# A change to a kernel

A Trainium2 kernel in raw Bass. Each change is traced through the code before it is run; then its result is given, and at the end why.

## The inputs

From the reference program:

~~~python
D_MODEL = 1024
BATCH = 1
SEQ = 512
DEPTH = 1
MIX_WIDTH = D_MODEL
DA_HEADS = 4
DA_QK_DIM = 64
DA_V_DIM = 2 * DA_QK_DIM
DA_WIDTH = DA_HEADS * DA_V_DIM
RET_HEADS = 4
RET_QK_DIM = 64
RET_V_DIM = 2 * RET_QK_DIM
RET_WIDTH = RET_HEADS * RET_V_DIM
Q_BLOCK = 128
RET_CHUNK = 128
EPS = 1e-6
DA_Q_COLS = DA_HEADS * 2 * DA_QK_DIM
DA_K_COLS = DA_HEADS * 2 * DA_QK_DIM
DA_V_COLS = DA_WIDTH
DA_G_COLS = DA_WIDTH
RET_Q_COLS = RET_HEADS * RET_QK_DIM
RET_K_COLS = RET_HEADS * RET_QK_DIM
RET_V_COLS = RET_WIDTH
RET_G_COLS = RET_WIDTH
IN_WIDTH = DA_Q_COLS + DA_K_COLS + DA_V_COLS + DA_G_COLS + RET_Q_COLS + RET_K_COLS + RET_V_COLS + RET_G_COLS
CONV_WIDTH = D_MODEL
CONV_K = 3
N_Q_HEADS = 16
N_KV_HEADS = 4
HEAD_DIM = 64
ATTN_WIDTH = N_Q_HEADS * HEAD_DIM
KV_WIDTH = N_KV_HEADS * HEAD_DIM
WINDOW = 128
BLOCK = 128
N_BRANCHES = 2
NEG_INF = -1e30
IN_COLS = sum(IN_SIZES)
SPLIT_POINTS = tuple(int(c) for c in np.cumsum(IN_SIZES)[:-1])
_drawn_inputs = setup_inputs
def setup_inputs(seed=0):
    out = dict(first_inputs(seed))
    for name, value in second_inputs(seed + 1).items():
        if name != "x":
            out[name + "_2"] = value
    return out
def setup_inputs(seed=0):
    import zlib
    import numpy as np
    out = dict(_drawn_inputs(seed))
    spreads = {}
    factors = {'norm_w': 3.102,
     'q_norm_w': 8.0,
     'k_norm_w': 8.0,
     'lambda_q1': 64.0,
     'lambda_q2': 3.71,
     'lambda_k2': 5.695,
     'subln_w': 8.0,
     'q_norm_g_2': 39.417,
     'k_norm_g_2': 33.595,
     'sinks_2': 64.0,
     'gate_b_2': 64.0,
     'norm_g_2': 3.589}
    for name, (base, spread) in spreads.items():
        noise = np.random.default_rng([zlib.crc32(name.encode()), seed]).standard_normal(out[name].shape)
        drawn = base * np.exp(spread * noise) if base else spread * noise
        out[name] = __import__('jax').numpy.asarray(drawn.astype(out[name].dtype))
    for name, factor in factors.items():
        out[name] = (out[name] * factor).astype(out[name].dtype)
    return out
~~~

## The kernel

This version passes the check below. Parts that the changes do not touch are left out, as marked.

~~~python
from contextlib import ExitStack
import concourse.bass as bass
from concourse import mybir
F32 = mybir.dt.float32
F32R = mybir.dt.float32r
I32 = mybir.dt.int32
ALU = mybir.AluOpType
ACT = mybir.ActivationFunctionType
AXX = mybir.AxisListType.X
P = 128
S = 512
ST = S // P
D = 1024
KC = D // P
EPS = 1e-6
LAMBDA_INIT = 0.8 - 0.6
HD = 64
QK_SCALE = HD ** -0.5
DA_HEADS = 4
RET_HEADS = 4
KV_HEADS = 4
GROUP = 4
TAB = (2 * ST - 1) * P
CENTRE = (ST - 1) * P
BIG = 1e30
R_GATE = 3 * KC
R_KW = R_GATE + 2 * KC
ROWS = R_KW + 5
SLOTS = 4
SPLIT_AHEAD = 2
RSQRT_SEED = 0x5F3759DF
NAT, TRA = "natural", "transposed"
(U_K, U_Q, U_V, U_RQK, U_RV, U_GA, U_GR, U_O0, U_O1, U_KV, U_Q20, U_Q21, U_Z0, U_Z1) = range(14)
U_CONV = 14
U_GATE_A = U_CONV + KC
U_GATE_B = U_GATE_A + KC // 2
U_OUT = U_GATE_B + KC // 2
UNITS = U_OUT + 2
PIECES = 4 * UNITS
# ... lines 40 to 58 left out
UNIT = [unit_columns(u) for u in range(UNITS)]
NATURAL_BEFORE = [sum(UNIT[v][0] == NAT for v in range(u)) for u in range(UNITS)]
DA_STEPS = DA_HEADS * ST
WIN_STEPS = ST * KV_HEADS
DA_FIRST = 4 * U_RQK
RET_FIRST = DA_STEPS + 6
WIN_FIRST = 4 * U_Z0 + 5
XS_HOOKS = (9, 10, 11, 12, 13, 14, 20, 21)
TURNS = [("KT", U_Q, 0), ("QT", U_V, 0), ("KT2", U_Q20, 0), ("QT2", U_Q21, 0), ("QT2", U_Z0, 4)]
def steps_after(n, half):
    out = []
    i = 2 * n + half
    if 0 <= i < 4:
        out.append(("XT", 4 + i))
    i = 2 * (n - 4 * U_O1 - 1) + half
    if 0 <= i < 4:
        out.append(("XT", KC + i))
    i = 2 * (n - 4 * U_KV) + half - 1
    if 0 <= i < 4:
        out.append(("XT", KC + 4 + i))
    for b, unit in enumerate((U_K, U_KV)):
        i = 2 * (n - 4 * unit) + half
        if i == 4:
            out.append(("RS_X", b))
        if i == 6:
            out.append(("RS_ROW", b))
    if (n, half) == (2, 1):
        out.append(("ROWS", 0))
    i = 2 * (n - 4 * U_GA) + half
    if 2 <= i < 2 + 2 * KC and i % 2 == 0:
        out.append(("GATE", i // 2 - 1))
    for kind, unit, first in TURNS:
        j = 2 * (n - 4 * unit) + half - (4 if kind == "QT" else 3)
        if 0 <= j < 4:
            out.append((kind, first + j))
    i = 2 * (n - 4 * U_KV) + half
    if i in XS_HOOKS:
        out.append(("XS", XS_HOOKS.index(i)))
    if (n, half) == (3, 0):
        out.append(("DECAYS", 0))
    g = 2 * (n - DA_FIRST) + half
    if 3 <= g < DA_STEPS + 3:
        out.append(("AV", g - 3))
    if 2 <= g < DA_STEPS + 2:
        out.append(("TW", g - 2))
    if 0 <= g < DA_STEPS:
        out.append(("S", g))
# ... lines 106 to 117 left out
    h, odd = divmod(g - RET_FIRST, 2)
    if not odd:
        if 0 <= h < RET_HEADS:
            out += [("KV", h), ("RS", h)]
        if 1 <= h < RET_HEADS + 1:
            out.append(("RA", h - 1))
    finals = {20: 0, 21: 1, 23: 2, 25: 3, 27: 4, 29: 5, 31: 6, 34: 7}
    if g in finals:
        out.append(("F", finals[g]))
    if odd and 1 <= h < RET_HEADS + 1:
        out.append(("RB", h - 1))
    k, phase = divmod(2 * (n - WIN_FIRST) + half, 3)
    if phase == 0:
# ... lines 131 to 145 left out
def tiles_wait(n, half):
    k, phase = divmod(2 * (n - WIN_FIRST) + half, 3)
    return half == 1 and 0 <= k < WIN_STEPS + 2 and phase in (0, 1)
STEPS = {(n, half): steps_after(n, half) for n in range(PIECES) for half in range(2)}
BANK_T_USERS = ("KT", "QT", "TW", "F", "KT2", "QT2", "TP")
T_USE = {}
# ... lines 152 to 156 left out
def tiles_done(n, half):
    u, q = divmod(n, 4)
    if UNIT[u][0] == TRA:
        return [(u, q)] if half == 1 else []
    return [(u, 2 * half), (u, 2 * half + 1)] if q == 3 else []
def build(nc, a):
    with ExitStack() as ctx:
        def sb(name, shape, dt=F32, stack=ctx):
            return stack.enter_context(nc.sbuf_tensor(name, shape, dt))
        def sem(name):
            return ctx.enter_context(nc.semaphore(name))
# ... lines 168 to 174 left out
        ident = sb("ident", [P, P])
        mask = sb("mask", [P, 2 * P])
        own = sb("own", [P, P])
        cols = sb("cols", [P, ROWS])
        norm_cols = sb("norm_cols", [P, 2 * KC])
        qws = sb("qws", [P, 1]); q2ws = sb("q2ws", [P, 1]); sub_s = sb("sub_s", [P, 1])
        lam_s = sb("lam_s", [P, 2]); lam_e = sb("lam_e", [P, 2]); neg_lam = sb("neg_lam", [P, 1])
        lam_j = sb("lam_j", [P, HD])
        dec = sb("dec", [P, 8]); dec_a = sb("dec_a", [P, 8]); dec_e = sb("dec_e", [P, 8])
# ... lines 184 to 198 left out
        kw, qw, k2w, q2w, sub_w = (cols[:, r:r + 1] for r in range(R_KW, ROWS))
        start = ExitStack()
        x_in = sb("x_in", [P, ST, D], stack=start)
        sq_x = sb("sq_x", [P, ST, D], stack=start)
        norm_rows = sb("norm_rows", [2 * KC, P], stack=start)
        rows = sb("rows", [ROWS, P], stack=start); lam_v = sb("lam_v", [P, 4, HD], stack=start)
# ... lines 205 to 216 left out
        prob = sb("prob", [P, 2, 2, S], stack=one)
# ... lines 218 to 221 left out
        sq = sb("sq", [P, S], stack=one)
# ... lines 223 to 236 left out
        stage = prob[:].rearrange("p a b s -> p (a b) s")
# ... lines 238 to 270 left out
        def q2(h):
            if h < 8:
                return q2_stack[:, h, :].rearrange("p (s q) -> p s q", s=ST)
            return (yc_hi if h < 12 else yc_lo)[:, 2:2 + ST, (h % 4) * P:(h % 4 + 1) * P]
        def halves(c):
            return (slice(0, HD), slice(HD, P))[::1 - 2 * c]
        stage2 = prob2[:].rearrange("p a b s -> p (a b s)").rearrange("p (t s) -> p t s", t=4)
        proj = ctx.enter_context(nc.psum_tensor("proj", [P, SLOTS, S], F32))
        score = ctx.enter_context(nc.psum_tensor("score", [P, 2, S], F32))
        bank_t = ctx.enter_context(nc.psum_tensor("bank_t", [P, S], F32))
        bank_o = ctx.enter_context(nc.psum_tensor("bank_o", [P, S], F32))
        def o2_heads(rows_, odd):
            return bank_o[rows_, :].rearrange("p (c odd q) -> p c odd q", c=2, odd=2)[:, :, odd, :]
        x_landed = [sem(f"x_landed{s}") for s in range(ST)]
        x_again = sem("x_again")
        norms_landed = sem("norms_landed"); norms_turned = sem("norms_turned"); norms_ready = sem("norms_ready")
        params = sem("params")
        rows_turned = sem("rows_turned")
        raw_landed = [sem(f"raw_landed{i}") for i in range(SLOTS)]
        hi_done = sem("hi_done")
        w_split = sem("w_split")
        piece_done = sem("piece_done")
        natural_done = sem("natural_done")
        evacuated = [sem(f"evacuated{b}") for b in range(SLOTS)]
        xt_done = sem("xt_done")
        xt_hi_done = sem("xt_hi_done")
        xt_split = sem("xt_split")
# ... lines 298 to 300 left out
        rs_done = sem("rs_done")
        diag_done = sem("diag_done"); rs_turned = sem("rs_turned"); rs_row_done = sem("rs_row_done")
        xt_scaled = sem("xt_scaled")
        dec_abs = sem("dec_abs"); dec_exp = sem("dec_exp")
        lam_sum = sem("lam_sum"); lam_exp = sem("lam_exp")
        weights_ready = sem("weights_ready")
# ... lines 307 to 333 left out
        def wait_tile(eng, u, j):
            if UNIT[u][0] == NAT and j < 3:
                eng.wait_ge(natural_done, 3 * NATURAL_BEFORE[u] + j + 1)
            else:
                eng.wait_ge(piece_done, 4 * u + j + 1)
        def wait_evacuated(eng, u, j):
            eng.wait_ge(evacuated[j], u + 1)
        def bank(u, j):
            return proj[:, j, :]
        turn_banks = [bank_t, bank_o]
        xt_banks = [score[:, 0, :], score[:, 1, :], bank_o[:], bank_t[:]]
        N_PARAMS = 18
        block = ctx.enter_context(nc.Block())
        @block.sync
        def _(sp):
            def load_piece(n):
                u, q = divmod(n, 4)
                kind, cols = UNIT[u]
                if kind == NAT:
                    w, c = cols[0]
                    src = a[w][0, 256 * q:256 * q + 256, c:c + 512].rearrange("(k p) c -> p k c", p=P)
                    dst = w_raw[:, n % SLOTS, :].rearrange("p (k c) -> p k c", k=2)
                else:
                    w, c = cols[q]
                    src = a[w][0, :, c:c + P].rearrange("(k p) c -> p k c", p=P)
                    dst = w_raw[:, n % SLOTS, :].rearrange("p (k c) -> p k c", k=KC)
                sp.dma_start(dst, src).then_inc(raw_landed[n % SLOTS], 16)
            for s in range(ST):
                sp.dma_start(x_in[:, s, :], a["x"][0, s * P:(s + 1) * P, :]).then_inc(x_landed[s], 16)
                if s == 1:
                    load_piece(0)
            def load_parameters():
                sp.dma_start(rows[0:R_GATE, :], a["conv_w_2"][0].rearrange("k (t p) -> (k t) p", p=P)).then_inc(params, 16)
                sp.dma_start(rows[R_GATE:R_KW, :], a["gate_b_2"].rearrange("o (t p) -> (o t) p", p=P)).then_inc(params, 16)
                for i, w in enumerate(("k_norm_w", "q_norm_w", "k_norm_g_2", "q_norm_g_2")):
                    for h in range(2):
                        sp.dma_start(rows[R_KW + i:R_KW + i + 1, h * HD:(h + 1) * HD], a[w]).then_inc(params, 16)
                sp.dma_start(rows[ROWS - 1:ROWS, :], a["subln_w"]).then_inc(params, 16)
                for i, w in enumerate(("lambda_q1", "lambda_q2", "lambda_k1", "lambda_k2")):
                    sp.dma_start(lam_v[:, i, :], a[w][0, :].partition_broadcast(P)).then_inc(params, 16)
                for i, w in enumerate(("ret_decay_fwd", "ret_decay_bwd")):
                    sp.dma_start(dec[:, 4 * i:4 * i + 4], a[w][0, :].partition_broadcast(P)).then_inc(params, 16)
                sp.dma_start(sink[:], a["sinks_2"][0, :].partition_broadcast(P)).then_inc(params, 16)
            for n in range(1, PIECES):
                if n == SLOTS:
                    load_parameters()
                if n >= SLOTS:
                    sp.wait_ge(piece_done, n - SLOTS + 1)
                load_piece(n)
            for h in range(2):
                for s in range(ST):
                    wait_evacuated(sp, U_OUT + h, s)
                    sp.dma_start(a["out"][0, s * P:(s + 1) * P, h * 512:(h + 1) * 512],
                                 x1[:, s, h * 512:(h + 1) * 512]).then_inc(out_written, 16)
            sp.wait_ge(out_written, 16 * 2 * ST)
        @block.gpsimd
        def _(pool):
            pool.memset(ident[:], 0.0).then_inc(pool_chain, 1)
            pool.wait_ge(pool_chain, 1)
            pool.affine_select(out=ident[:], in_=ident[:], compare_op=ALU.not_equal, fill=1.0, base=0,
                               pattern=[[-1, P]], channel_multiplier=1).then_inc(setup, 1)
            pool.iota(table[:, 0, :].bitcast(I32), pattern=[[1, TAB]], base=-CENTRE, channel_multiplier=-1).then_inc(setup, 1)
            pool.memset(mask[:], 0.0).then_inc(pool_chain, 1)
            pool.wait_ge(pool_chain, 2)
            pool.affine_select(out=mask[:], in_=mask[:], compare_op=ALU.is_ge, fill=BIG, base=P,
                               pattern=[[-1, 2 * P]], channel_multiplier=1).then_inc(pool_chain, 1)
            pool.wait_ge(pool_chain, 3)
            pool.affine_select(out=mask[:], in_=mask[:], compare_op=ALU.is_ge, fill=BIG, base=-1,
                               pattern=[[1, 2 * P]], channel_multiplier=-1).then_inc(pool_chain, 1)
            pool.memset(own[:], 1.0).then_inc(pool_chain, 1)
            pool.wait_ge(pool_chain, 5)
            pool.affine_select(out=own[:], in_=own[:], compare_op=ALU.is_ge, fill=0.0, base=0,
                               pattern=[[1, P]], channel_multiplier=-1).then_inc(setup_mask, 1)
            for n in range(PIECES):
                slot = n % SLOTS
                pool.wait_ge(raw_landed[slot], 16 * (n // SLOTS) + 16)
                if n >= SLOTS:
                    pool.wait_ge(piece_done, n - SLOTS + 1)
                pool.tensor_scalar(w_hi[:, slot, :], w_raw[:, slot, :], 1.0, 1.0, ALU.mult, ALU.mult).then_inc(hi_done, 1)
        @block.scalar
        def _(act):
# ... lines 415 to 417 left out
            def done(ins):
                chain[0] += 1
                ins.then_inc(act_chain, 1)
                act.wait_ge(act_chain, chain[0])
            def take_xt(m):
                b, c = divmod(m, KC)
                act.wait_ge(xt_done, m + 1)
                if m == KC + 4:
                    act.wait_ge(ssq_done, 3 * ST)
                act.activation(x_raw[b][0][:, c, :], xt_banks[c % 4], ACT.Copy, scale=norm_cols[:, m:m + 1]).then_inc(xt_hi_done, 1)
            def row_squares(s):
                act.wait_ge(x_landed[s], 16)
                act.activation(sq_x[:, s, :], x_in[:, s, :], ACT.Square, accum_out=ssq[:, s:s + 1]).then_inc(ssq_done, 1)
            row_squares(0)
            row_squares(1)
            act.wait_ge(norms_ready, 1)
            for c in range(4):
                take_xt(c)
            row_squares(2)
            row_squares(3)
            squares = [0]
            def square(dst, src):
                if squares[0]:
                    act.wait_ge(sq_used, squares[0])
                act.activation(dst, src, ACT.Square).then_inc(sq_done, 1)
                squares[0] += 1
            def distance_table(h):
                act.activation(table[:, h % 2, :], diff[:], ACT.Abs, scale=2.0 ** (-8.0 * (h + 1) / DA_HEADS)).then_inc(distance_done, 1)
            last_tanh = ()
            def take_low(m):
                act.wait_ge(av2_done, m + 1)
                if m:
                    act.wait_ge(o2_gated, m)
                for odd in range(2):
                    act.activation(o2_sum[odd * HD:(odd + 1) * HD, :, :], o2_heads(slice(HD, P), odd), ACT.Copy).then_inc(o2_low, 1)
            def take_retention(m):
                act.wait_ge(rt_done, m + 1)
                if m == 6:
                    act.wait_ge(av_done, DA_STEPS)
                dst = rkT[:, m, :] if m < 2 else q_decT[:, m - 2, :] if m < 6 else rqT[:, m - 6, :]
                act.activation(dst, score[:, m % 2, :], ACT.Copy).then_inc(rt_free, 1)
            for n in range(PIECES):
                for half in range(2):
# ... lines 461 to 463 left out
                    for u, j in tiles_done(n, half):
# ... lines 465 to 468 left out
                        wait_tile(act, u, j)
                        b = bank(u, j)
                        if u in (U_K, U_Q):
                            if u == U_Q:
                                act.wait_ge(heads_done, ST)
                            act.wait_ge(rs_done, 1)
                            act.activation(stage[:, j, :], b, ACT.Copy, scale=rs_x[:, 0, j:j + 1]).then_inc(evacuated[j], 1)
                            if u == U_K:
                                wait_evacuated(act, u, j)
                                square(sq[:], stage[:, j, :])
                        elif u == U_V:
                            act.wait_ge(t_done, T_USE[("KT", 3)] + 1)
                            act.activation(va[:, j, :], b, ACT.Copy, scale=rs_x[:, 0, j:j + 1]).then_inc(evacuated[j], 1)
                        elif u == U_RQK:
                            act.wait_ge(t_done, T_USE[("KT", 3)] + 1)
                            act.activation(rqk[:, j, 0:256], b[:, 0:256], ACT.Copy, scale=rs_x[:, 0, j:j + 1])
# ... lines 485 to 524 left out
                            last_tanh = (u, j)
                            if u < U_GATE_A:
                                act.activation(th2[:], b, ACT.Tanh, scale=0.5).then_inc(th_done, 1)
                            else:
                                t = 2 * ((u - U_GATE_A) % (KC // 2)) + j // 2 + (KC if u >= U_GATE_B else 0)
                                act.activation(th2[:], b, ACT.Tanh, bias=half_b[:, t:t + 1], scale=0.5).then_inc(evacuated[j], 1)
                    if (n, half) == (4 * U_Q + 3, 1):
                        for j in range(ST):
                            wait_evacuated(act, U_Q, j)
                            square(sq[:], stage[:, j, :])
                    for kind, m in STEPS[(n, half)]:
                        if kind == "XT":
                            take_xt(m)
                        elif kind == "RS_ROW":
                            act.wait_ge(rs_turned, m + 1)
                            act.activation(rs_row[m], bank_o[:], ACT.Copy).then_inc(rs_row_done, 1)
                        elif kind == "ROWS":
                            act.wait_ge(dec_abs, 1)
                            act.activation(dec_e[:], dec_a[:], ACT.Exp, scale=-1.0).then_inc(dec_exp, 1)
                            act.wait_ge(lam_sum, 1)
                            act.activation(lam_e[:], lam_s[:], ACT.Exp).then_inc(lam_exp, 1)
                        elif kind == "KT":
                            if m == 0:
                                act.wait_ge(weights_ready, 1)
                            act.wait_ge(t_done, T_USE[(kind, m)] + 1)
                            for mp in range(2):
# ... lines 551 to 554 left out
                        elif kind == "QT":
                            act.wait_ge(t_done, T_USE[(kind, m)] + 1)
                            for mp in range(2):
                                here, _ = halves(mp)
                                act.activation(q_stack[here, 2 * m + mp, :], bank_t[here, :], ACT.Copy, scale=qws[here, :]).then_inc(qk_hi_done, 1)
                        elif kind == "TW":
                            act.wait_ge(t_done, T_USE[(kind, m)] + 1)
                            if m >= 2:
                                act.wait_ge(av_done, m - 1)
                            act.activation(wT[:, m % 2, :], bank_t[:], ACT.Copy).then_inc(t_free, 1)
                        elif kind == "S":
                            act.wait_ge(neg_max, m + 1)
# ... lines 567 to 587 left out
                        elif kind == "KT2":
                            act.wait_ge(t_done, T_USE[(kind, m)] + 1)
                            act.activation(k2_hi[:, m, :], bank_t[:], ACT.Copy, scale=k2w).then_inc(qk2_hi_done, 1)
                        elif kind == "QT2":
                            act.wait_ge(t_done, T_USE[(kind, m)] + 1)
# ... lines 593 to 611 left out
                        elif kind == "TP":
                            tiles = 1 if m < KV_HEADS else 2
                            act.wait_ge(pT_done, m + 1)
                            if m:
                                act.wait_ge(av2_done, m)
                            act.activation(pT_hi[:, 0:tiles, :, :], pT[:, 0:tiles, :, :], ACT.Copy).then_inc(pT_hi_done, 1)
                    if (n, half) == (4 * U_V, 0):
                        act.wait_ge(diff_done, 1)
                        act.wait_ge(rs_turned, 1)
                        distance_table(0)
                        distance_table(1)
                    if (n, half) == (4 * U_RQK, 0):
                        act.wait_ge(decay_arg, 1)
# ... lines 625 to 630 left out
        def _(dve):
            chain = [0]
            def done(ins):
                chain[0] += 1
                ins.then_inc(dve_chain, 1)
                dve.wait_ge(dve_chain, chain[0])
            def rsqrt(n, width):
                v, y, t = rs_v[:, 0:n], rs_y[:, 0:n], rs_t[:, 0:n]
                done(dve.tensor_scalar(v, v, 1.0 / width, EPS, ALU.mult, ALU.add))
                done(dve.tensor_scalar(t.bitcast(I32), v.bitcast(I32), 1, None, ALU.logical_shift_right))
                done(dve.tensor_scalar(y.bitcast(I32), t.bitcast(I32), -1.0, float(RSQRT_SEED), ALU.mult, ALU.add))
                for _ in range(3):
                    done(dve.scalar_tensor_tensor(out=t, in0=y, scalar=-0.5, in1=y, op0=ALU.mult, op1=ALU.mult))
                    done(dve.tensor_tensor(t, t, v, ALU.mult))
                    done(dve.scalar_tensor_tensor(out=y, in0=t, scalar=1.5, in1=y, op0=ALU.add, op1=ALU.mult))
            def take_xt_low(m):
                b, c = divmod(m, KC)
                dve.wait_ge(xt_hi_done, m + 1)
                dve.scalar_tensor_tensor(out=x_raw[b][1][:, c, :], in0=xt_banks[c % 4], scalar=norm_cols[:, m:m + 1],
                                         in1=x_raw[b][0][:, c, :].bitcast(F32), op0=ALU.mult, op1=ALU.subtract).then_inc(xt_split, 1)
            def split_piece(n):
                slot = n % SLOTS
                dve.wait_ge(hi_done, n + 1)
                dve.tensor_tensor(w_lo[:, slot, :], w_raw[:, slot, :], w_hi[:, slot, :].bitcast(F32),
                                  ALU.subtract).then_inc(w_split, 1)
            dve.wait_ge(norms_turned, 1)
            dve.tensor_copy(norm_cols[:], bank_t[:, 0:2 * KC]).then_inc(norms_ready, 1)
            dve.wait_ge(norms_ready, 1)
            split_piece(0)
            for c in range(4):
                take_xt_low(c)
            split_piece(1)
            def prepare_parameters():
                dve.wait_ge(params, 16 * N_PARAMS)
                done(dve.tensor_scalar(dec_a[:], dec[:], -1.0, None, ALU.mult))
                dve.tensor_tensor(dec_a[:], dec_a[:], dec[:], ALU.max).then_inc(dec_abs, 1)
                dve.wait_ge(rows_turned, 1)
                done(dve.tensor_copy(cols[:], bank_t[:, 0:ROWS]))
                done(dve.tensor_tensor_reduce(lam_j[:], lam_v[:, 0, :], lam_v[:, 2, :], 1.0, 0.0, ALU.mult, ALU.add, lam_s[:, 0:1]))
                dve.tensor_tensor_reduce(lam_j[:], lam_v[:, 1, :], lam_v[:, 3, :], 1.0, 0.0, ALU.mult, ALU.add,
                                         lam_s[:, 1:2]).then_inc(lam_sum, 1)
                dve.tensor_scalar(q2ws[:], q2w, QK_SCALE, None, ALU.mult)
                dve.tensor_scalar(sub_s[:], sub_w, 1.0 - LAMBDA_INIT, 0.5, ALU.mult, ALU.mult)
                dve.tensor_scalar(neg_sink[:], sink[:], -1.0, None, ALU.mult)
                dve.tensor_scalar(half_b[:], gate_b, 0.5, None, ALU.mult)
                dve.tensor_scalar(qws[:], qw, QK_SCALE, None, ALU.mult).then_inc(weights_ready, 1)
                dve.wait_ge(dec_exp, 1)
                done(dve.tensor_scalar(dec_z[:], dec_e[:], 2.0, None, ALU.add))
                done(dve.reciprocal(dec_z[:], dec_z[:]))
                done(dve.tensor_tensor(dec_z[:], dec_z[:], dec_e[:], ALU.mult))
                done(dve.tensor_tensor(dec_q[:], dec_z[:], dec_z[:], ALU.mult))
                done(dve.tensor_scalar(dec_p[:], dec_q[:], 1.0 / 17, None, ALU.mult))
                for k in range(15, 2, -2):
                    done(dve.scalar_tensor_tensor(out=dec_p[:], in0=dec_p[:], scalar=1.0 / k, in1=dec_q[:], op0=ALU.add, op1=ALU.mult))
                done(dve.scalar_tensor_tensor(out=dec_p[:], in0=dec_p[:], scalar=1.0, in1=dec_z[:], op0=ALU.add, op1=ALU.mult))
                done(dve.tensor_scalar(dec_p[:], dec_p[:], 2.0, None, ALU.mult))
                done(dve.scalar_tensor_tensor(out=log_g[:], in0=dec[:], scalar=0.0, in1=dec_p[:], op0=ALU.min, op1=ALU.subtract))
                done(dve.tensor_scalar(neg_log_b[:], log_g[:, 4:8], -1.0, None, ALU.mult))
                dve.wait_ge(lam_exp, 1)
                done(dve.scalar_tensor_tensor(out=neg_lam[:], in0=lam_e[:, 1:2], scalar=LAMBDA_INIT, in1=lam_e[:, 0:1],
                                              op0=ALU.subtract, op1=ALU.subtract))
                dve.wait_ge(setup, 2)
                dve.tensor_copy(diff[:], table[:, 0, :].bitcast(I32)).then_inc(diff_done, 1)
            def prepare_decays():
                dve.wait_ge(diff_done, 1)
                minus_p = diff[:, CENTRE:CENTRE + 1]
                for k, (sign, steps) in enumerate(((-1.0, 1.0), (1.0, P), (1.0, P - 1.0), (-1.0, 0.0))):
                    dve.tensor_scalar(steps_to[:, k:k + 1], minus_p, sign, float(steps), ALU.mult, ALU.add).then_inc(dve_chain, 1)
                    chain[0] += 1
                dve.wait_ge(dve_chain, chain[0])
                for k in range(4):
                    dve.tensor_scalar(ret_c[:, k, :], log_g[:, 4 * (k % 2):4 * (k % 2) + 4], steps_to[:, k:k + 1], None, ALU.mult)
                dve.tensor_scalar(ret_c[:, 4:6, :], log_g[:].rearrange("p (c h) -> p c h", c=2), float(P), None, ALU.mult)
                near = diff[:, CENTRE:CENTRE + P]
                for h in range(RET_HEADS):
                    done(dve.tensor_scalar(dmat[:, h, :], near, neg_log_b[:, h:h + 1], None, ALU.mult))
                    last = dve.scalar_tensor_tensor(out=dmat[:, h, :], in0=near, scalar=log_g[:, h:h + 1], in1=dmat[:, h, :],
                                                    op0=ALU.mult, op1=ALU.min)
                last.then_inc(decay_arg, 1)
            sums = [0]
            def head_sums(dst, buf, heads):
                sums[0] += 1
                dve.wait_ge(sq_done, sums[0])
                dve.tensor_reduce(dst, buf.rearrange("p (h d) -> p h d", h=heads), AXX, ALU.add).then_inc(sq_used, 1)
# ... lines 715 to 803 left out
            def take_steps(n, half):
                for kind, m in STEPS[(n, half)]:
                    if kind == "XT":
                        take_xt_low(m)
                    elif kind == "RS_X":
# ... lines 809 to 814 left out
                        if m == 0:
                            dve.tensor_scalar(rs_k[:], rs_y[:, 0:ST], QK_SCALE, None, ALU.mult)
                        dve.tensor_copy(rs_x[:, m, :], rs_y[:, 0:ST]).then_inc(rs_done, 1)
                        dve.memset(ones[m], 1.0)
                        dve.tensor_tensor(diag[m].rearrange("p (s r) -> p s r", s=ST), ident[:].unsqueeze(1).broadcast_to([P, ST, P]),
                                          rs_y[:, 0:ST].unsqueeze(2).broadcast_to([P, ST, P]), ALU.mult).then_inc(diag_done, 1)
                        dve.wait_ge(diag_done, m + 1)
                    elif kind == "ROWS":
                        prepare_parameters()
                    elif kind == "DECAYS":
                        prepare_decays()
                    elif kind in ("KT", "QT"):
                        for mp in range(2):
                            here, there = halves(mp)
                            dve.wait_ge(qk_hi_done, 2 * T_USE[(kind, m)] + mp + 1)
                            dst, high, scale = (k_lo2, k_hi2, kw) if kind == "KT" else (q_stack, q_stack, qws)
                            b = turn_banks[m % 2 if kind == "KT" else 0]
                            for r in ((here, there) if kind == "KT" else (there,)):
# ... lines 833 to 859 left out
                    elif kind == "S":
# ... lines 861 to 867 left out
                        for mp in range(2):
                            dve.tensor_tensor_reduce(prob[:, sl, mp, :], score[:, mp, :], table[:, h % 2, CENTRE - i * P:CENTRE - i * P + S],
                                                     1.0, -3e38, ALU.subtract, ALU.max, mx[:, sl, mp:mp + 1]).then_inc(score_read, 1)
                        dve.wait_ge(score_read, 2 * m + 2)
                        dve.tensor_scalar(neg_mx[:, sl, :], mx[:, sl, :], -1.0, None, ALU.mult).then_inc(neg_max, 1)
                    elif kind == "W":
                        sl = m % 2
# ... lines 875 to 981 left out
                    elif kind == "AG":
# ... lines 983 to 985 left out
                        for odd in range(2):
                            r = slice(odd * HD, (odd + 1) * HD)
                            dve.wait_ge(o2_low, 2 * m + odd + 1)
                            dve.tensor_tensor(o2_sum[r, :, :], o2_heads(slice(0, HD), odd), o2_sum[r, :, :], ALU.add).then_inc(o2_summed, 1)
                        dve.wait_ge(o2_summed, 2 * m + 2)
                        g2 = gT2[:, 2 * j:2 * j + 2, i * P:(i + 1) * P]
                        dve.scalar_tensor_tensor(out=g2, in0=o2_sum[:], scalar=0.5, in1=g2, op0=ALU.mult, op1=ALU.mult).then_inc(o2_gated, 1)
                    elif kind == "OS":
                        dve.wait_ge(o2_gated, WIN_STEPS)
                        done(dve.tensor_copy(o2_hi[:, m, :], gT2[:, m, :]))
                        dve.tensor_tensor(o2_lo[:, m, :], gT2[:, m, :], o2_hi[:, m, :].bitcast(F32), ALU.subtract).then_inc(o2_split, 1)
            for n in range(PIECES):
                if n + SPLIT_AHEAD < PIECES:
                    split_piece(n + SPLIT_AHEAD)
                for half in range(2):
                    if n < WIN_FIRST:
                        take_tiles(n, half)
                    take_steps(n, half)
                    if half == 0 and tiles_wait(n - 1, 1):
                        take_tiles(n - 1, 1)
                    if n >= WIN_FIRST and not tiles_wait(n, half):
                        take_tiles(n, half)
        @block.tensor
        def _(pe):
            def products(out, left, right, first, last):
                pe.matmul(out, left[0], right[0], start=first, stop=False)
                pe.matmul(out, left[0], right[1], start=False, stop=False)
                return pe.matmul(out, left[1], right[0], start=False, stop=last)
            def transposes(step, sources, outs):
                if step[0] == "TP" and step[1]:
                    pe.wait_ge(pT_done, step[1])
                elif step[0] == "KT":
                    if step[1] >= 2:
                        pe.wait_ge(t_free, T_USE[step] - 1)
                elif T_USE[step]:
                    pe.wait_ge(t_free, T_USE[step])
                for src, dst in zip(sources, outs):
                    last = pe.transpose(dst, src, ident[:])
                last.then_inc(t_done, 1)
            def quarters(t):
                return [t[:, c * P:(c + 1) * P] for c in range(4)]
            def step(kind, m):
                if kind == "XT":
                    b, c = divmod(m, KC)
                    if b:
                        for s in range(ST):
                            wait_evacuated(pe, U_O0 + c // 4, s)
                    if c >= 4:
                        pe.wait_ge(xt_split, m - 3)
                    for src, dst in zip([x_rows[b][:, s, c * P:(c + 1) * P] for s in range(ST)], quarters(xt_banks[c % 4])):
                        last = pe.transpose(dst, src, ident[:])
                    last.then_inc(xt_done, 1)
                elif kind == "RS_ROW":
                    pe.wait_ge(diag_done, m + 1)
                    pe.wait_ge(xt_split, KC * m + KC - 1)
                    pe.matmul(bank_o[:], ones[m], diag[m], start=True, stop=True).then_inc(rs_turned, 1)
                elif kind == "ROWS":
                    pe.wait_ge(params, 16 * N_PARAMS)
                    pe.wait_ge(xt_split, KC)
                    pe.transpose(bank_t[:, 0:ROWS], rows[:], ident[0:ROWS, 0:ROWS]).then_inc(rows_turned, 1)
                elif kind in ("KT", "QT"):
                    pe.wait_ge(heads_done, ST if kind == "KT" else 2 * ST)
                    src = k_heads if kind == "KT" else stage
                    transposes((kind, m), [src[:, s, m * P:(m + 1) * P] for s in range(ST)], quarters(turn_banks[m % 2 if kind == "KT" else 0]))
                elif kind == "S":
                    h, i = divmod(m, ST)
# ... lines 1052 to 1063 left out
                elif kind == "AV":
                    h, i = divmod(m, ST)
                    pe.wait_ge(t_free, T_USE[("TW", m)] + 1)
                    if m == 0:
                        for j in range(ST):
                            wait_evacuated(pe, U_V, j)
                    if i == 0 and h:
                        pe.wait_ge(o_free, h)
# ... lines 1072 to 1146 left out
                elif kind == "AV2":
# ... lines 1148 to 1156 left out
                    for c in range(tiles):
                        v_parts = v2[:, i - c, j, :, :].rearrange("p c d -> p (c d)")
                        pe.matmul(bank_o[:], v_parts, pT_hi[:, c, :, :].rearrange("p r q -> p (r q)"), start=c == 0, stop=False)
                        last = pe.matmul(bank_o[:], v_parts, pT_lo[:, c, :, :].rearrange("p r q -> p (r q)"), start=False, stop=c == tiles - 1)
                    last.then_inc(av2_done, 1)
            pe.wait_ge(setup, 1)
            pe.wait_ge(norms_landed, 32)
            pe.transpose(bank_t[:, 0:2 * KC], norm_rows[:], ident[0:2 * KC, 0:2 * KC]).then_inc(norms_turned, 1)
            pe.wait_ge(norms_ready, 1)
            for s in range(ST):
                pe.wait_ge(x_landed[s], 16)
                for c in range(4):
                    last = pe.transpose(xt_banks[c][:, s * P:(s + 1) * P], x_in[:, s, c * P:(c + 1) * P], ident[:])
                    if s == ST - 1:
                        last.then_inc(xt_done, 1)
            for n in range(PIECES):
                u, q = divmod(n, 4)
                slot = n % SLOTS
                if u in (U_KV, U_Q20, U_Q21):
                    left = x_raw[1]
                elif u in (U_O0, U_O1):
                    left = (mix_hi, mix_lo)
                elif u >= U_OUT:
                    left = (yc_hi, yc_lo)
                else:
                    left = (xt_hi, xt_lo)
                if UNIT[u][0] == NAT:
                    w = [t[:, slot, :].rearrange("p (k c) -> p k c", k=2) for t in (w_hi, w_lo)]
                    order = [(kk, s) for kk in range(2) for s in range(ST)] if q < 3 else [(kk, s) for s in range(ST) for kk in range(2)]
                    for e, (kk, s) in enumerate(order):
                        if q == 0 and kk == 0 and u:
                            pe.wait_ge(evacuated[s], u)
                        if u in (U_K, U_KV) and (s == 0 or q == 3):
                            pe.wait_ge(xt_split, (KC if u == U_KV else 0) + 2 * q + kk + 1)
                        if u == U_O0 and (s == 0 or q == 3):
                            pe.wait_ge(mixed, 2 * q + kk + 1)
                        if u == U_OUT and (s == 0 or q == 3):
                            pe.wait_ge(merged, 2 * q + kk + 1)
                        if e == 0:
                            pe.wait_ge(w_split, n + 1)
                        k = 2 * q + kk
                        last = products(bank(u, s), [t[:, k, s * P:(s + 1) * P] for t in left], [t[:, kk, :] for t in w],
                                        k == 0, k == KC - 1)
                        if e == 7:
                            last.then_inc(piece_done, 1)
                        elif q == 3 and kk == 1:
                            last.then_inc(natural_done, 1)
# ... lines 1204 to 1206 left out
                else:
# ... lines 1208 to 1217 left out
                    pe.wait_ge(evacuated[q], u)
                    pe.wait_ge(w_split, n + 1)
                    for k in range(KC):
                        last = products(bank(u, q), [t[:, k, :] for t in w], [t[:, k, :] for t in right], k == 0, k == KC - 1)
                        if k == KC - 1:
                            last.then_inc(piece_done, 1)
                        if k % 4 == 3:
                            for kind, m in STEPS[(n, k // 4)]:
                                step(kind, m)
_INS = ["x", "norm_w", "w_in", "q_norm_w", "k_norm_w", "lambda_q1", "lambda_k1", "lambda_q2", "lambda_k2", "subln_w",
        "ret_decay_fwd", "ret_decay_bwd", "w_out", "norm_g_2", "w_in_2", "conv_w_2", "q_norm_g_2", "k_norm_g_2",
        "sinks_2", "w_conv_out_2", "w_attn_out_2", "gate_b_2", "w_out_2"]
def kernel(**inputs):
# ... lines 1231 to 1236 left out
    for name in _INS:
        v = _np.ascontiguousarray(inputs[name])
        arrays[f"in_{name}_dram"] = v
        args[name] = nc.dram_tensor(f"in_{name}_dram", v.shape, _mybir.dt.from_np(v.dtype), kind="ExternalInput").ap()
    args["out"] = nc.dram_tensor("out_0_dram", (1, S, D), _mybir.dt.float32, kind="ExternalOutput").ap()
# ... lines 1242 to 1245 left out
~~~

## The check

Each version is built for the chip and then run in the instruction-level simulator with its race detector on. The run must end, and the outputs must be finite and agree with the reference within bounds. A version can fail by a data race, a semaphore race, a deadlock, NaN or inf, wrong values, a read of memory that it has not written, or a refusal by the build. The simulator fills memory that was never written with NaN and refuses most reads of bytes that still belong to an earlier tile.

## Change 1, to the kernel above

~~~diff
--- before.py
+++ after.py
@@ -27,7 +27,7 @@
 R_KW = R_GATE + 2 * KC
 ROWS = R_KW + 5
 SLOTS = 4
-SPLIT_AHEAD = 2
+SPLIT_AHEAD = 3
 RSQRT_SEED = 0x5F3759DF
 NAT, TRA = "natural", "transposed"
 (U_K, U_Q, U_V, U_RQK, U_RV, U_GA, U_GR, U_O0, U_O1, U_KV, U_Q20, U_Q21, U_Z0, U_Z1) = range(14)
@@ -68,8 +68,8 @@
 def steps_after(n, half):
     out = []
     i = 2 * n + half
-    if 0 <= i < 4:
-        out.append(("XT", 4 + i))
+    if 0 <= i < 6:
+        out.append(("XT", 2 + i))
     i = 2 * (n - 4 * U_O1 - 1) + half
     if 0 <= i < 4:
         out.append(("XT", KC + i))
@@ -82,8 +82,10 @@
             out.append(("RS_X", b))
         if i == 6:
             out.append(("RS_ROW", b))
-    if (n, half) == (2, 1):
+    if (n, half) == (3, 1):
         out.append(("ROWS", 0))
+    if (n, half) == (4 * U_V, 1):
+        out.append(("PARAMS", 0))
     i = 2 * (n - 4 * U_GA) + half
     if 2 <= i < 2 + 2 * KC and i % 2 == 0:
         out.append(("GATE", i // 2 - 1))
@@ -94,7 +96,7 @@
     i = 2 * (n - 4 * U_KV) + half
     if i in XS_HOOKS:
         out.append(("XS", XS_HOOKS.index(i)))
-    if (n, half) == (3, 0):
+    if (n, half) == (4 * U_V + 2, 1):
         out.append(("DECAYS", 0))
     g = 2 * (n - DA_FIRST) + half
     if 3 <= g < DA_STEPS + 3:
@@ -121,7 +123,7 @@
             out += [("KV", h), ("RS", h)]
         if 1 <= h < RET_HEADS + 1:
             out.append(("RA", h - 1))
-    finals = {20: 0, 21: 1, 23: 2, 25: 3, 27: 4, 29: 5, 31: 6, 34: 7}
+    finals = {21: 0, 22: 1, 23: 2, 25: 3, 27: 4, 29: 5, 33: 6, 35: 7}
     if g in finals:
         out.append(("F", finals[g]))
     if odd and 1 <= h < RET_HEADS + 1:
@@ -358,10 +360,10 @@
                     src = a[w][0, :, c:c + P].rearrange("(k p) c -> p k c", p=P)
                     dst = w_raw[:, n % SLOTS, :].rearrange("p (k c) -> p k c", k=KC)
                 sp.dma_start(dst, src).then_inc(raw_landed[n % SLOTS], 16)
-            for s in range(ST):
-                sp.dma_start(x_in[:, s, :], a["x"][0, s * P:(s + 1) * P, :]).then_inc(x_landed[s], 16)
-                if s == 1:
-                    load_piece(0)
+            for i in range(4):
+                cols_i = slice(256 * i, 256 * i + 256)
+                sp.dma_start(x_in[:, :, cols_i], a["x"][0, :, cols_i].rearrange("(s p) c -> p s c", p=P)).then_inc(x_landed[i], 16)
+                load_piece(i)
             def load_parameters():
                 sp.dma_start(rows[0:R_GATE, :], a["conv_w_2"][0].rearrange("k (t p) -> (k t) p", p=P)).then_inc(params, 16)
                 sp.dma_start(rows[R_GATE:R_KW, :], a["gate_b_2"].rearrange("o (t p) -> (o t) p", p=P)).then_inc(params, 16)
@@ -374,11 +376,9 @@
                 for i, w in enumerate(("ret_decay_fwd", "ret_decay_bwd")):
                     sp.dma_start(dec[:, 4 * i:4 * i + 4], a[w][0, :].partition_broadcast(P)).then_inc(params, 16)
                 sp.dma_start(sink[:], a["sinks_2"][0, :].partition_broadcast(P)).then_inc(params, 16)
-            for n in range(1, PIECES):
-                if n == SLOTS:
-                    load_parameters()
-                if n >= SLOTS:
-                    sp.wait_ge(piece_done, n - SLOTS + 1)
+            load_parameters()
+            for n in range(SLOTS, PIECES):
+                sp.wait_ge(piece_done, n - SLOTS + 1)
                 load_piece(n)
             for h in range(2):
                 for s in range(ST):
@@ -426,15 +426,12 @@
                     act.wait_ge(ssq_done, 3 * ST)
                 act.activation(x_raw[b][0][:, c, :], xt_banks[c % 4], ACT.Copy, scale=norm_cols[:, m:m + 1]).then_inc(xt_hi_done, 1)
             def row_squares(s):
-                act.wait_ge(x_landed[s], 16)
+                for i in range(4):
+                    act.wait_ge(x_landed[i], 16)
                 act.activation(sq_x[:, s, :], x_in[:, s, :], ACT.Square, accum_out=ssq[:, s:s + 1]).then_inc(ssq_done, 1)
-            row_squares(0)
-            row_squares(1)
             act.wait_ge(norms_ready, 1)
-            for c in range(4):
-                take_xt(c)
-            row_squares(2)
-            row_squares(3)
+            take_xt(0)
+            take_xt(1)
             squares = [0]
             def square(dst, src):
                 if squares[0]:
@@ -473,9 +470,6 @@
                                 act.wait_ge(heads_done, ST)
                             act.wait_ge(rs_done, 1)
                             act.activation(stage[:, j, :], b, ACT.Copy, scale=rs_x[:, 0, j:j + 1]).then_inc(evacuated[j], 1)
-                            if u == U_K:
-                                wait_evacuated(act, u, j)
-                                square(sq[:], stage[:, j, :])
                         elif u == U_V:
                             act.wait_ge(t_done, T_USE[("KT", 3)] + 1)
                             act.activation(va[:, j, :], b, ACT.Copy, scale=rs_x[:, 0, j:j + 1]).then_inc(evacuated[j], 1)
@@ -528,6 +522,10 @@
                             else:
                                 t = 2 * ((u - U_GATE_A) % (KC // 2)) + j // 2 + (KC if u >= U_GATE_B else 0)
                                 act.activation(th2[:], b, ACT.Tanh, bias=half_b[:, t:t + 1], scale=0.5).then_inc(evacuated[j], 1)
+                    if n == 4 * U_K + 3:
+                        for j in (2 * half, 2 * half + 1):
+                            wait_evacuated(act, U_K, j)
+                            square(sq[:], stage[:, j, :])
                     if (n, half) == (4 * U_Q + 3, 1):
                         for j in range(ST):
                             wait_evacuated(act, U_Q, j)
@@ -535,10 +533,13 @@
                     for kind, m in STEPS[(n, half)]:
                         if kind == "XT":
                             take_xt(m)
+                            if m in (4, 5):
+                                row_squares(2 * m - 8)
+                                row_squares(2 * m - 7)
                         elif kind == "RS_ROW":
                             act.wait_ge(rs_turned, m + 1)
                             act.activation(rs_row[m], bank_o[:], ACT.Copy).then_inc(rs_row_done, 1)
-                        elif kind == "ROWS":
+                        elif kind == "PARAMS":
                             act.wait_ge(dec_abs, 1)
                             act.activation(dec_e[:], dec_a[:], ACT.Exp, scale=-1.0).then_inc(dec_exp, 1)
                             act.wait_ge(lam_sum, 1)
@@ -615,7 +616,7 @@
                             if m:
                                 act.wait_ge(av2_done, m)
                             act.activation(pT_hi[:, 0:tiles, :, :], pT[:, 0:tiles, :, :], ACT.Copy).then_inc(pT_hi_done, 1)
-                    if (n, half) == (4 * U_V, 0):
+                    if (n, half) == (4 * U_V + 3, 0):
                         act.wait_ge(diff_done, 1)
                         act.wait_ge(rs_turned, 1)
                         distance_table(0)
@@ -657,15 +658,17 @@
             dve.tensor_copy(norm_cols[:], bank_t[:, 0:2 * KC]).then_inc(norms_ready, 1)
             dve.wait_ge(norms_ready, 1)
             split_piece(0)
-            for c in range(4):
-                take_xt_low(c)
+            take_xt_low(0)
+            take_xt_low(1)
             split_piece(1)
+            def prepare_columns():
+                dve.wait_ge(params, 16 * N_PARAMS)
+                dve.wait_ge(rows_turned, 1)
+                done(dve.tensor_copy(cols[:], bank_t[:, 0:ROWS]))
+                dve.tensor_scalar(qws[:], qw, QK_SCALE, None, ALU.mult).then_inc(weights_ready, 1)
             def prepare_parameters():
-                dve.wait_ge(params, 16 * N_PARAMS)
                 done(dve.tensor_scalar(dec_a[:], dec[:], -1.0, None, ALU.mult))
                 dve.tensor_tensor(dec_a[:], dec_a[:], dec[:], ALU.max).then_inc(dec_abs, 1)
-                dve.wait_ge(rows_turned, 1)
-                done(dve.tensor_copy(cols[:], bank_t[:, 0:ROWS]))
                 done(dve.tensor_tensor_reduce(lam_j[:], lam_v[:, 0, :], lam_v[:, 2, :], 1.0, 0.0, ALU.mult, ALU.add, lam_s[:, 0:1]))
                 dve.tensor_tensor_reduce(lam_j[:], lam_v[:, 1, :], lam_v[:, 3, :], 1.0, 0.0, ALU.mult, ALU.add,
                                          lam_s[:, 1:2]).then_inc(lam_sum, 1)
@@ -673,7 +676,6 @@
                 dve.tensor_scalar(sub_s[:], sub_w, 1.0 - LAMBDA_INIT, 0.5, ALU.mult, ALU.mult)
                 dve.tensor_scalar(neg_sink[:], sink[:], -1.0, None, ALU.mult)
                 dve.tensor_scalar(half_b[:], gate_b, 0.5, None, ALU.mult)
-                dve.tensor_scalar(qws[:], qw, QK_SCALE, None, ALU.mult).then_inc(weights_ready, 1)
                 dve.wait_ge(dec_exp, 1)
                 done(dve.tensor_scalar(dec_z[:], dec_e[:], 2.0, None, ALU.add))
                 done(dve.reciprocal(dec_z[:], dec_z[:]))
@@ -820,6 +822,8 @@
                                           rs_y[:, 0:ST].unsqueeze(2).broadcast_to([P, ST, P]), ALU.mult).then_inc(diag_done, 1)
                         dve.wait_ge(diag_done, m + 1)
                     elif kind == "ROWS":
+                        prepare_columns()
+                    elif kind == "PARAMS":
                         prepare_parameters()
                     elif kind == "DECAYS":
                         prepare_decays()
@@ -995,9 +999,9 @@
                         done(dve.tensor_copy(o2_hi[:, m, :], gT2[:, m, :]))
                         dve.tensor_tensor(o2_lo[:, m, :], gT2[:, m, :], o2_hi[:, m, :].bitcast(F32), ALU.subtract).then_inc(o2_split, 1)
             for n in range(PIECES):
-                if n + SPLIT_AHEAD < PIECES:
-                    split_piece(n + SPLIT_AHEAD)
                 for half in range(2):
+                    if half == 1 and n + SPLIT_AHEAD < PIECES:
+                        split_piece(n + SPLIT_AHEAD)
                     if n < WIN_FIRST:
                         take_tiles(n, half)
                     take_steps(n, half)
@@ -1005,6 +1009,8 @@
                         take_tiles(n - 1, 1)
                     if n >= WIN_FIRST and not tiles_wait(n, half):
                         take_tiles(n, half)
+                    if (n, half) == (0, 0):
+                        split_piece(2)
         @block.tensor
         def _(pe):
             def products(out, left, right, first, last):
@@ -1030,6 +1036,10 @@
                     if b:
                         for s in range(ST):
                             wait_evacuated(pe, U_O0 + c // 4, s)
+                    if b == 0 and c % 2 == 0:
+                        pe.wait_ge(x_landed[c // 2], 16)
+                    if m == 3:
+                        pe.wait_ge(norms_ready, 1)
                     if c >= 4:
                         pe.wait_ge(xt_split, m - 3)
                     for src, dst in zip([x_rows[b][:, s, c * P:(c + 1) * P] for s in range(ST)], quarters(xt_banks[c % 4])):
@@ -1160,15 +1170,10 @@
                         last = pe.matmul(bank_o[:], v_parts, pT_lo[:, c, :, :].rearrange("p r q -> p (r q)"), start=False, stop=c == tiles - 1)
                     last.then_inc(av2_done, 1)
             pe.wait_ge(setup, 1)
+            step("XT", 0)
             pe.wait_ge(norms_landed, 32)
             pe.transpose(bank_t[:, 0:2 * KC], norm_rows[:], ident[0:2 * KC, 0:2 * KC]).then_inc(norms_turned, 1)
-            pe.wait_ge(norms_ready, 1)
-            for s in range(ST):
-                pe.wait_ge(x_landed[s], 16)
-                for c in range(4):
-                    last = pe.transpose(xt_banks[c][:, s * P:(s + 1) * P], x_in[:, s, c * P:(c + 1) * P], ident[:])
-                    if s == ST - 1:
-                        last.then_inc(xt_done, 1)
+            step("XT", 1)
             for n in range(PIECES):
                 u, q = divmod(n, 4)
                 slot = n % SLOTS
@@ -1183,6 +1188,24 @@
                 if UNIT[u][0] == NAT:
                     w = [t[:, slot, :].rearrange("p (k c) -> p k c", k=2) for t in (w_hi, w_lo)]
                     order = [(kk, s) for kk in range(2) for s in range(ST)] if q < 3 else [(kk, s) for s in range(ST) for kk in range(2)]
+                    if n == 0:
+                        order = []
+                        for kk in range(2):
+                            for l, r in ((0, 0), (1, 0), (0, 1)):
+                                if l == r:
+                                    pe.wait_ge(hi_done, 1)
+                                    pe.wait_ge(xt_hi_done, kk + 1)
+                                elif l:
+                                    pe.wait_ge(xt_split, kk + 1)
+                                else:
+                                    pe.wait_ge(w_split, 1)
+                                for s in range(ST):
+                                    last = pe.matmul(bank(u, s), left[l][:, kk, s * P:(s + 1) * P], w[r][:, kk, :],
+                                                     start=kk + l + r == 0, stop=False)
+                            if kk:
+                                last.then_inc(piece_done, 1)
+                            for kind, m in STEPS[(0, kk)]:
+                                step(kind, m)
                     for e, (kk, s) in enumerate(order):
                         if q == 0 and kk == 0 and u:
                             pe.wait_ge(evacuated[s], u)
~~~

### Trace

1. Hunks in order.
- `SPLIT_AHEAD` 2→3: w_split lead.
- `steps_after`: XT 2..7 at halves 0..5; ROWS moves from (2,1) to (3,1); new PARAMS at (8,1); DECAYS moves to (10,1); `finals` shifted.
- sync: x loaded by column groups; pieces 0..3 loaded unconditionally; then the parameters.
- scalar: take_xt 0,1 only up front; row squares after XT 4 and 5; U_K squares collected at n=3; Exp work under PARAMS; distance tables at (11,0).
- vector: `prepare_columns` (cols, qws, weights_ready) split from `prepare_parameters`; splits moved to half 1; `split_piece(2)` after (0,0).
- tensor: XT waits on x_landed and norms_ready; new n=0 product order.

2. x loads. `x_in[:, :, cols_i]` takes [128,4,256] from a source of the same shape. XT c reads columns 128c to 128c+127 for all s, so c=0,2,4,6 wait x_landed[0..3], and an odd c shares its group. `row_squares` waits all four. Piece n still increments raw_landed[n%4], and pieces 4 and up wait piece_done. Parameter DMAs count 1+1+8+1+4+2+1 = 18 = N_PARAMS. This closes.

3. Early banks. XT 0 and 1 go to score 0 and 1, XT 2 to bank_o, XT 3 to bank_t. The norm transpose also writes bank_t; `if m == 3: pe.wait_ge(norms_ready, 1)` puts XT 3 after the vector copy. XT 4 waits xt_split 1, and XT 7 waits 4. RS_ROW at (3,0) waits xt_split 7, which covers XT 6 in bank_o. ROWS waits 8, which covers XT 7 in bank_t. This closes.

4. New n=0 products. For kk=0 the order is hi·hi, lo·hi, hi·lo over four different banks; `start=kk + l + r == 0` is true once per bank, so each bank's bits are cleared once, as the Trainium skill's PSUM page requires. The waits are hi_done 1, xt_hi_done kk+1, xt_split kk+1 and w_split 1. piece_done rises on the final matmul. `order = []` leaves the e loop empty. All three product pairs are present.

5. Does the early schedule deadlock? Vector order: split 0, low 0, low 1, split 1, low 2, split 2, split 3, low 3, low 4, split 4, low 5, low 6, RS_X, split 5, low 7. Split 4 needs hi_done 5, so piece_done 1. Piece 0 needs only xt_split 2 and w_split 1. Split 5 needs piece 1, which needs xt_split 4 and w_split 2, both earlier. Split 6 at (3,1) needs piece 2: xt_split 6 and w_split 3, both earlier. RS_X needs squares that the scalar queue issues by (1,1). In general split n+3 needs piece n-1 at half (n,1), and the vector steps up to (n,0) come first. No cycle appears in the printed lines.

6. U_K squares. At (3,0) scalar evacuates tiles 0,1, then squares them with sq_used between; at (3,1) tiles 2,3. The count of squares is still four, in tile order. The vector side is in the left-out `take_tiles`, but head_sums waits sq_done by count, and the counts agree.

7. PARAMS and DECAYS. At (8,1) vector raises dec_abs and lam_sum, scalar answers dec_exp and lam_exp, then vector raises diff_done. Decays at (10,1) follow on the same queue. Scalar waits diff_done at (11,0), and the first S step is at (12,0). The counts close. `q2w`, `sub_w` and `gate_b` read cols finished at (3,1) behind a `done` wait.

8. Storage lifetime. `rows` and `lam_v` belong to the `start` stack, and `prob` and `sq` to `one`. ROWS now reads `rows` at (3,1), after scalar begins writing stage (a view of prob) at (3,0); PARAMS reads `lam_v` at (8,1). Whether these share bytes depends on left-out allocation lines, so this stays open.

9. Finals. F 6 moves from half 31 to 33 and F 7 from 34 to 35. Piece 28 starts at half 32; mixed 7 is demanded only in piece 31. GATE 7 is at half 32, before F 7. F 6 now follows RB 3 (half 31), where before it preceded it in the list. The buffers are in left-out lines, so this is not settled.

10. Who protects bank_t between ROWS and the next user? The writer is `pe.transpose(bank_t[:, 0:ROWS], ...)` at (3,1). The reader is `done(dve.tensor_copy(cols[:], bank_t[:, 0:ROWS]))` in `prepare_columns`, inside `take_steps(3, 1)`. The next writer is KT 0: j = 2(n-4)+half-3 = 0 at (5,1), into `turn_banks[0]`, which is bank_t.

11. KT 0's own waits. `transposes` waits t_free only for `step[1] >= 2`, so KT 0 has none. It has `pe.wait_ge(heads_done, ST ...)`, that is 4. The heads come from U_K tiles, done at (3,0) and (3,1). The loop calls `take_tiles(n, half)` before `take_steps(n, half)` for n < 53, so if the fourth head is counted in `take_tiles(3, 1)`, as the printed structure suggests, it precedes the cols copy. Reaching 4 then says nothing of the copy. Before the change the copy sat at (2,1), ahead of all heads.

12. Does another wait cover it? Piece 5 waits w_split 6, raised by `split_piece(5)`, now at (2,1), before the copy. In the earlier kernel split 5 opened n=3, after ROWS at (2,1), so that path also held; it is now gone. Piece 4 waits w_split 5 and evacuated ≥ 1; the U_K evacuations on scalar depend on rs_done and tiles, not on cols. w_split 7 belongs to piece 6, and split 6 also precedes the copy in (3,1). `weights_ready` follows the copy but is waited only by scalar at KT 0, after `t_done`, so after the PE write. No printed step on PE between (3,1) and (5,1) waits on vector work after the copy.

13. So PE may write bank_t for KT 0 while vector still reads the parameter columns. Normally vector is well ahead by time, but no semaphore says so. KT 1 in bank_o is different: scalar's rs_row copy at (3,0) precedes the evacuation of tiles 2 and 3, which PE waits for.

14. Weighing. Pipeline counts, products and early banks close. The first fault met on the printed lines is the unordered pair on bank_t: vector's cols copy against PE's KT 0 transpose, because ROWS moved behind the heads and the larger split lead removed the w_split edge. The moved reads of `rows` and `lam_v` add a second possible race. The remaining doubt is the left-out place where heads_done is raised. The forecast is a data race.

Verdict before the run: it fails with a data race (chance of passing: 24 in 100).

### Result

The version failed with a data race.

~~~text
RaceCondition: Single-core race (core 0)
READ(rows) without proper synchronization with prior op WRITE(prob) which is Activation instruction #15, but this READ is only synchronized with Activation instructions through #14.
Prior Instruction I-786 : ACT Activation wait:S[rs_done]>=1 out=[dt.float32@prob_set:[[2048, 128], [1, 512]]] in=[dt.float32@proj_set:[[2048, 128], [1, 512]], 0, dt.float32@rs_x_set:[[8, 128], [1, 1]], 0] func=ActivationFunctionType.Copy  update:S[evacuated0]++1
Current Instruction I-3975 :  PE Matmult wait:S[xt_split]>=8 out=[dt.float32@bank_t_set:[[512, 128], [1, 45]]] in=[dt.float32@ident_set:[[128, 45], [1, 45]], dt.float32@rows_set:[[128, 45], [1, 128]]] start_tensor_calc=True stop_tensor_calc=True is_transpose=True tile_size=(64, 128) tile_position=(0, 0)  update:S[rows_turned]++1
~~~

## Trying a fix

Step 8 left this open. The message shows `rows` and `prob` sharing bytes: PE's ROWS transpose, after `xt_split` 8, reads `rows` without following ACT instruction #15, the first U_K evacuation into `stage`. Moving ROWS to (3,1) set it off; at (2,1) that read preceded the PE products that the evacuation awaits. `lam_v` follows `rows` in `start`, so it likely shares `prob` as well, yet PARAMS reads it at (8,1). Before the change ACT waited `lam_sum` at (2,1). Both reads need to end before `stage` is written. ROWS returns to (2,1), still after XT 7, the lambda sums join it, and ACT waits there. This also puts the `cols` copy before `heads_done`, closing steps 10 to 13; the remaining parameter arithmetic stays late.

~~~diff
--- before.py
+++ after.py
@@ -83,5 +83,5 @@
         if i == 6:
             out.append(("RS_ROW", b))
-    if (n, half) == (3, 1):
+    if (n, half) == (2, 1):
         out.append(("ROWS", 0))
     if (n, half) == (4 * U_V, 1):
@@ -540,4 +540,6 @@
                             act.wait_ge(rs_turned, m + 1)
                             act.activation(rs_row[m], bank_o[:], ACT.Copy).then_inc(rs_row_done, 1)
+                        elif kind == "ROWS":
+                            act.wait_ge(lam_sum, 1)
                         elif kind == "PARAMS":
                             act.wait_ge(dec_abs, 1)
@@ -666,11 +668,11 @@
                 dve.wait_ge(rows_turned, 1)
                 done(dve.tensor_copy(cols[:], bank_t[:, 0:ROWS]))
+                done(dve.tensor_tensor_reduce(lam_j[:], lam_v[:, 0, :], lam_v[:, 2, :], 1.0, 0.0, ALU.mult, ALU.add, lam_s[:, 0:1]))
+                dve.tensor_tensor_reduce(lam_j[:], lam_v[:, 1, :], lam_v[:, 3, :], 1.0, 0.0, ALU.mult, ALU.add,
+                                         lam_s[:, 1:2]).then_inc(lam_sum, 1)
                 dve.tensor_scalar(qws[:], qw, QK_SCALE, None, ALU.mult).then_inc(weights_ready, 1)
             def prepare_parameters():
                 done(dve.tensor_scalar(dec_a[:], dec[:], -1.0, None, ALU.mult))
                 dve.tensor_tensor(dec_a[:], dec_a[:], dec[:], ALU.max).then_inc(dec_abs, 1)
-                done(dve.tensor_tensor_reduce(lam_j[:], lam_v[:, 0, :], lam_v[:, 2, :], 1.0, 0.0, ALU.mult, ALU.add, lam_s[:, 0:1]))
-                dve.tensor_tensor_reduce(lam_j[:], lam_v[:, 1, :], lam_v[:, 3, :], 1.0, 0.0, ALU.mult, ALU.add,
-                                         lam_s[:, 1:2]).then_inc(lam_sum, 1)
                 dve.tensor_scalar(q2ws[:], q2w, QK_SCALE, None, ALU.mult)
                 dve.tensor_scalar(sub_s[:], sub_w, 1.0 - LAMBDA_INIT, 0.5, ALU.mult, ALU.mult)
~~~

PE reads `rows` before the products behind `stage`, and ACT passes `lam_sum` before writing it, so both old readers finish first. Scalar's XT 7 precedes its new wait in the (2,1) list, so no cycle appears, and `lam_sum` still rises once. No storage is added. The remaining risk lies in left-out lines: the moved finals, other buffers sharing storage, and late parameter users that once relied on `weights_ready`. A second hidden fault is possible, but the printed order favours a pass. Chance of passing: 72 in 100.

The patched version passed the check.

The run confirms a clean check of the patched version, which was not run on a chip. The patch cures the reported pair. It gives up ROWS at (3,1) and the late `lam_v` reads. That `lam_v` shares `prob` was a guess at left-out lines, so the `lam_sum` wait may be more order than that pair needs. No run tested that hunk alone, and none tested the `bank_t` pair by itself. On the printed lines a scalar wait for `rows_turned` before the first `stage` write looks like another place to order the `rows` pair with ROWS kept at (3,1); it would not order late `lam_v` reads, and it was not tried.

## Why change 1 failed

The rule, in the code and the message: where two allocation stacks reuse bytes, an overwrite through one must be ordered after the last read through the other, across engines by a path of semaphore waits and queue order. Before the change, PE's queue order gave that path for `rows`: ROWS at (2,1), then piece 3, whose products the evacuation of tile 0 waits for. For `lam_v`, scalar's wait for `lam_sum` at (2,1) came before its first `stage` write. On a chip the engines run unsynchronised (the Trainium skill's overview), so the parameters can be overwritten before the transpose; not run.

The trace in hindsight. Step 14 ranked another pair first, KT 0 over the `cols` copy in `bank_t`; the reported pair stood only as "a second possible race". Step 8 had it exactly but left it open for want of the allocation lines; the message settles the sharing for `rows`, not for `lam_v`. The `bank_t` pair was not reported. The patched version orders it on printed lines, wherever `heads_done` rises: the copy precedes `lam_sum`, scalar waits `lam_sum` before it evacuates U_K, and PE waits for those evacuations before KT 0. One detail of step 12 is false: at KT 0 scalar waits `weights_ready` before `t_done`, not after it. Its conclusion does not depend on that, since no printed PE step waits for `weights_ready`.

To carry over. When a read of a start-up buffer is moved later, find the first write into the buffers of the next allocation stack that may reuse its bytes, and check that this write is ordered after the moved read, directly or through other engines.
